# A change to a kernel

A Trainium2 kernel in Tile. Each change is traced through the code before it is run; then its result is given, and at the end why.

## The inputs

From the reference program:

~~~python
D_MODEL = 1024
BATCH = 1
SEQ = 2048
DEPTH = 1
CHUNK = 64
N_META = 16
N_MIXERS = 4
NORM_EPS = 1e-6
S5_GROUP = 16
S5_GROUPS = D_MODEL // S5_GROUP
S5_STATE = 64
S5_DT_MIN = 1e-3
S5_DT_MAX = 1e-1
RG_WIDTH = (4 * D_MODEL // 3) // 64 * 64
RG_BLOCKS = 16
RG_BLOCK = RG_WIDTH // RG_BLOCKS
RG_CONV = 4
RG_C = 8.0
SB_HEADS = 16
SB_HEAD_DIM = D_MODEL // SB_HEADS
SB_QBLOCK = 128
HG_HEADS = 8
HG_HEAD_DIM = D_MODEL // HG_HEADS
HG_BLOCK = math.gcd(CHUNK, N_META)
D_FF = (8 * D_MODEL // 3 + 127) // 128 * 128
FFN_CONV = 3
kernel_name = 'hybrid_streaming_encoder'
_first_inputs = setup_inputs
_narrow_inputs = setup_inputs
~~~

The reference program's inputs, by name, type and shape:

~~~text
x: float32 [1, 2048, 1024]
meta_tokens: float32 [16, 1024]
norm_mix: float32 [1, 1024]
norm_ffn: float32 [1, 1024]
s5_w_in: float32 [1, 1024, 1024]
s5_lam_re: float32 [1, 64, 64]
s5_lam_im: float32 [1, 64, 64]
s5_log_dt: float32 [1, 64]
s5_b_re: float32 [1, 64, 64, 16]
s5_b_im: float32 [1, 64, 64, 16]
s5_c_re: float32 [1, 64, 16, 64]
s5_c_im: float32 [1, 64, 16, 64]
s5_d: float32 [1, 1024]
s5_w_glu: float32 [1, 1024, 2048]
rg_w_in: float32 [0, 1024, 2688]
rg_conv_w: float32 [0, 4, 1344]
rg_conv_b: float32 [0, 1344]
rg_w_a: float32 [0, 16, 84, 84]
rg_b_a: float32 [0, 1344]
rg_w_i: float32 [0, 16, 84, 84]
rg_b_i: float32 [0, 1344]
rg_lambda: float32 [0, 1344]
rg_w_out: float32 [0, 1344, 1024]
sb_w_qkv: float32 [0, 1024, 3072]
sb_q_norm: float32 [0, 64]
sb_k_norm: float32 [0, 64]
sb_w_out: float32 [0, 1024, 1024]
hg_w_in: float32 [0, 1024, 4096]
hg_gamma: float32 [1, 1024]
hg_o_norm: float32 [0, 1024]
hg_w_out: float32 [0, 1024, 1024]
ffn_w_up: float32 [1, 1024, 5632]
ffn_conv_w: float32 [1, 3, 5632]
ffn_conv_b: float32 [1, 5632]
ffn_w_down: float32 [1, 2816, 1024]
~~~

## The kernel

This version passes the check below.

~~~python
import itertools
import math
from contextlib import ExitStack
import concourse.bass as bass
import concourse.tile as tile
from concourse import mybir
from concourse.masks import make_identity
from concourse._compat import with_exitstack
F16 = mybir.dt.float16
F32 = mybir.dt.float32
AF = mybir.ActivationFunctionType
ALU = mybir.AluOpType
P = 128
D = 1024
DK = 8
T = 16
NCB = 8
G = 8
FF = 2816
NF = 22
EPS = 1e-6
WS = 16.0
YS = 0.25
GS = 64.0
AS = 1.0 / 16.0
def _split(v, bits):
    m, e = math.frexp(v)
    return math.ldexp(math.floor(m * 2.0 ** bits), e - bits)
TWO_PI = 2.0 * math.pi
CW1 = _split(TWO_PI, 10)
CW2 = _split(TWO_PI - CW1, 10)
CW3 = TWO_PI - CW1 - CW2
RND = 1.5 * 2.0 ** 23
PI_IN = 3.1415925
@with_exitstack
def tile_kernel(ctx: ExitStack, tc: tile.TileContext, x, meta, norm_mix, norm_ffn, w_in, lam_re, lam_im, log_dt,
                b_re, b_im, c_re, c_im, d_skip, w_glu, w_up, conv_w, conv_b, w_down, out):
    nc = tc.nc
    V, A, PE, PO, SY = nc.vector, nc.scalar, nc.tensor, nc.gpsimd, nc.sync
    x3 = x[0].rearrange("(k t) d -> t k d", t=T)
    o3 = out[0].rearrange("(k t) d -> t k d", t=T)
    const = ctx.enter_context(tc.tile_pool(name="const", bufs=1))
    dram = ctx.enter_context(tc.tile_pool(name="dram", bufs=1, space=bass.MemoryType.DRAM))
    ident = const.tile([P, P], F32, name="ident")
    make_identity(nc, ident)
    mhalf = const.tile([P, 1], F32, name="mhalf")
    V.memset(mhalf, -0.5)
    gains = const.tile([P, 16], F32, name="gains")
    cwt = const.tile([P, 4, 44], F32, name="cwt")
    yd = dram.tile([T, P, D], F32, name="yd")
    ymd = dram.tile([P, 2, NCB], F32, name="ymd")
    h1d = dram.tile([T, P, D], F32, name="h1d")
    def rstd_of(pool, ss, n, nm):
        ms = pool.tile([P, 1], F32, tag="ms", bufs=4, name=f"ms{nm}")
        PO.tensor_scalar(ms[:n], ss[:n], 1.0 / D, EPS, op0=ALU.mult, op1=ALU.add)
        r = pool.tile([P, 1], F32, tag="rs", bufs=4, name=f"rs{nm}")
        PO.tensor_tensor(r[:n], ms[:n], mhalf[:n], op=ALU.pow)
        return r
    def mm3(ps, sh, sl, mh, ml, first, last):
        PE.matmul(out=ps, lhsT=sh, rhs=mh, start=first, stop=False)
        PE.matmul(out=ps, lhsT=sh, rhs=ml, start=False, stop=False)
        PE.matmul(out=ps, lhsT=sl, rhs=mh, start=False, stop=last)
    ctx.enter_context(tc.manual_schedule())
    psum = ctx.enter_context(tc.tile_pool(name="psum", bufs=2, space=bass.MemoryType.PSUM))
    cl = ctx.enter_context(ExitStack())
    big = cl.enter_context(tc.tile_pool(name="big", bufs=1))
    gl = cl.enter_context(tc.tile_pool(name="gl", bufs=1))
    wg, yT, gps, wg_eng = [], {}, {}, [PO]
    def alloc_wg():
        wg.extend(big.tile([P, DK, 2 * D], F16, tag=f"big{i}", name=f"wg{i}") for i in range(2))
    def split_wg(i, pool, tag, bufs):
        dk, hh = divmod(i, 2)
        cs_ = slice(D * hh, D * hh + D)
        st = pool.tile([P, D], F32, tag=tag, bufs=bufs, name=f"gst{dk}_{hh}")
        PO.dma_start(out=st, in_=w_glu[0, dk * P:(dk + 1) * P, cs_])
        yield
        if wg_eng[0] is V:
            A.activation(wg[0][:, dk, cs_], st, AF.Copy, scale=GS)
            V.scalar_tensor_tensor(wg[1][:, dk, cs_], st, GS, wg[0][:, dk, cs_], op0=ALU.mult, op1=ALU.subtract)
        else:
            A.activation(st, st, AF.Copy, scale=GS)
            A.copy(wg[0][:, dk, cs_], st)
            PO.tensor_tensor(wg[1][:, dk, cs_], st, wg[0][:, dk, cs_], op=ALU.subtract)
    yts = {}
    def load_y(t, tile_of, d0=0, d1=DK):
        yts[t] = tile_of("yt", [P, D], F32, f"yt{t}_{d0}")
        SY.dma_start(out=yts[t][:, 0:P * (d1 - d0)], in_=yd[t, :, P * d0:P * d1])
    def prep_y(t, tile_of, d0=0, d1=DK):
        w = P * (d1 - d0)
        if t not in yT:
            yT[t] = gl.tile([P, 2, DK, P], F16, tag="yT", bufs=2, name=f"yT_{t}")
        yt = yts.pop(t)
        yh = [tile_of("yh", [P, D], F16, f"yh{t}_{d0}_{i}") for i in range(2)]
        A.activation(yh[0][:, 0:w], yt[:, 0:w], AF.Copy, scale=YS)
        V.scalar_tensor_tensor(yh[1][:, 0:w], yt[:, 0:w], YS, yh[0][:, 0:w], op0=ALU.mult, op1=ALU.subtract)
        for i in range(2):
            SY.dma_start_transpose(out=yT[t][:, i, d0:d1], in_=yh[i][:, 0:w])
    def glu_mm(t, d0=0, d1=DK):
        if t not in gps:
            tags = ("u", "u", "v", "v") if t % 2 == 0 else ("t", "t", "y", "y")
            gps[t] = [psum.tile([P, 512], F32, tag=tags[i], name=f"g{t}_{i}") for i in range(4)]
        for dk in range(d0, d1):
            for (a, b) in ((0, 0), (0, 1), (1, 0)):
                for o in range(4):
                    PE.matmul(out=gps[t][o], lhsT=yT[t][:, a, dk], rhs=wg[b][:, dk, 512 * o:512 * o + 512],
                              start=(dk == 0 and a + b == 0), stop=(dk == DK - 1 and a == 1))
    with ExitStack() as c2:
        ld = c2.enter_context(tc.tile_pool(name="ld", bufs=2, side="right"))
        s5 = c2.enter_context(tc.tile_pool(name="s5", bufs=1, side="right"))
        hnT = [big.tile([P, DK, T, P], F16, tag=f"big{i}", name=f"hnT{i}") for i in range(2)]
        hmT = [big.tile([P, DK, T], F16, name=f"hmT{i}") for i in range(2)]
        hl = s5.tile([P, 2, 2, D], F16, tag="yf", name="hl")
        junk = s5.tile([P, D], F32, tag="Toep", name="junk")
        xslots = {}
        def load_x(r, eng):
            if r == T:
                xt = s5.tile([P, D], F32, tag="tmp", name="xm")
            elif r < 3 or r >= 13:
                tag, bufs = (("S", 2), ("S", 2), ("Z", 1))[r if r < 3 else r - 13]
                xt = s5.tile([P, D], F32, tag=tag, bufs=bufs, name=f"xt{r}")
            else:
                if r % 2:
                    tag, bufs = (("Win", 1), ("CA", 2), ("CA", 2), ("U", 2), ("U", 2))[(r - 3) // 2]
                    xslots[r // 2] = s5.tile([P, 2, D], F32, tag=tag, bufs=bufs, name=f"xs{r}")
                xt = xslots[(r - 1) // 2 if r % 2 == 0 else r // 2][:, 1 - r % 2]
            n = P if r < T else T
            eng.dma_start(out=xt[:n], in_=x3[T - 1 - r] if r < T else meta)
            return xt
        def norm_a(r, xt):
            n = P if r < T else T
            ss = ld.tile([P, 1], F32, tag="ss", bufs=4, name=f"ss{r}")
            A.activation(junk[:n], xt[:n], AF.Square, accum_out=ss[:n])
            return rstd_of(ld, ss, n, f"a{r}")
        def norm_b(r, xt, rs):
            n = P if r < T else T
            hi, lo = hl[:n, r % 2, 0], hl[:n, r % 2, 1]
            A.activation(hi, xt[:n], AF.Copy, scale=rs[:n])
            V.scalar_tensor_tensor(lo, xt[:n], rs[:n], hi, op0=ALU.mult, op1=ALU.subtract)
            for t, s in zip(hnT if r < T else hmT, (hi, lo)):
                SY.dma_start_transpose(out=t[:, :, r, :] if r < T else t, in_=s)
        NG = NCB * G
        pre = s5.tile([P, NG, T + 1], F32, name="pre")
        pim = s5.tile([P, NG, T + 1], F32, name="pim")
        coef = s5.tile([P, 4, NG], F32, name="coef")
        asc = s5.tile([P, 7, 2, 32], F32, name="asc")
        sgn = const.tile([P, 1], F32, name="sgn")
        eye = const.tile([P, T], F32, name="eye")
        ddg = s5.tile([P, NCB, T], F32, name="ddg")
        def setup_load():
            gst = ld.tile([16, P], F32, tag="gst", bufs=1, name="gst")
            SY.dma_start(out=gst[0:8], in_=norm_mix[0].rearrange("(a p) -> a p", p=P))
            SY.dma_start(out=gst[8:16], in_=norm_ffn[0].rearrange("(a p) -> a p", p=P))
            return gst
        def setup(gst):
            tg = psum.tile([P, 512], F32, tag="t", name="tg")
            PE.transpose(out=tg[:, 0:16], in_=gst, identity=ident[:16, :16])
            V.tensor_scalar(gains[:, 0:8], tg[:, 0:8], WS, None, op0=ALU.mult)
            V.tensor_copy(gains[:, 8:16], tg[:, 8:16])
        def zero_kd():
            zero = ld.tile([P, 7 * T], F32, tag="zero", bufs=1, name="zero")
            V.memset(zero, 0.0)
            for i in range(2):
                SY.dma_start(out=kd[i].rearrange("h g x -> (h g) x")[:, 0:7 * T], in_=zero)
        def params():
            V.memset(sgn[0:64], 1.0)
            V.memset(sgn[64:128], -1.0)
            lst = ld.tile([64, 2, 2, 64], F32, tag="lst", bufs=1, name="lst")
            for i, l in enumerate((lam_re, lam_im)):
                for c in range(2):
                    A.dma_start(out=lst[:, i, c], in_=l[0])
            ldt = ld.tile([64, 1], F32, tag="ldt", bufs=1, name="ldt")
            A.dma_start(out=ldt, in_=log_dt.rearrange("a g -> g a"))
            def tmp(nm):
                t = ld.tile([P, NG], F32, tag=f"q_{nm}", bufs=1, name=f"q_{nm}")
                return t
            ee, mag, n, s, hs, co, abm = (tmp(v) for v in ("ee", "mag", "n", "s", "hs", "co", "abm"))
            V.memset(ee, math.e)
            dt = ld.tile([64, 1], F32, tag="dt", bufs=1, name="dt")
            yield
            PO.tensor_tensor(dt, ee[:64, 0:1], ldt, op=ALU.pow)
            yield
            zst = ld.tile([64, 2, 2, 64], F32, tag="zst", bufs=1, name="zst")
            V.tensor_scalar(zst, lst, dt, None, op0=ALU.mult)
            yield
            lam = ld.tile([P, 4, NG], F32, tag="lam", bufs=1, name="lam")
            tl = psum.tile([P, 4, NG], F32, tag="t", name="tl")
            for j, src in enumerate((lst, zst)):
                for i in range(2):
                    PE.transpose(out=tl[:, 2 * j + i], in_=src[:, i].rearrange("g c p -> g (c p)"),
                                 identity=ident[:64, :64])
            V.tensor_copy(lam, tl)
            lr, li, z, an = (lam[:, i] for i in range(4))
            dcol = ld.tile([P, NCB], F32, tag="dcol", bufs=1, name="dcol")
            SY.dma_start(out=dcol, in_=d_skip[0].rearrange("(cb c) -> c cb", c=P))
            yield
            for i in range(16):
                PO.tensor_tensor(mag[:, 4 * i:4 * i + 4], ee[:, 4 * i:4 * i + 4], z[:, 4 * i:4 * i + 4], op=ALU.pow)
                if i % 2:
                    yield
            V.tensor_reduce(eye, ident.rearrange("p (g h) -> p h g", h=T), axis=mybir.AxisListType.X, op=ALU.add)
            V.tensor_scalar(n, an, 1.0 / TWO_PI, RND, op0=ALU.mult, op1=ALU.add)
            V.tensor_tensor(ddg, dcol.unsqueeze(2).to_broadcast([P, NCB, T]),
                            eye.unsqueeze(1).to_broadcast([P, NCB, T]), op=ALU.mult)
            V.tensor_scalar(n, n, -RND, None, op0=ALU.add)
            for cst in (CW1, CW2, CW3):
                V.scalar_tensor_tensor(an, n, -cst, an, op0=ALU.mult, op1=ALU.add)
            V.tensor_scalar(an, an, PI_IN, -PI_IN, op0=ALU.min, op1=ALU.max)
            yield
            A.activation(s, an, AF.Sin)
            A.activation(hs, an, AF.Sin, scale=0.5)
            den, t1, t2, cr, ci = (tmp(v) for v in ("den", "t1", "t2", "cr", "ci"))
            V.memset(pre[:, :, 0], 1.0)
            V.memset(pim[:, :, 0], 0.0)
            V.tensor_tensor(t1, lr, lr, op=ALU.mult)
            V.tensor_tensor(t2, li, li, op=ALU.mult)
            V.tensor_tensor(den, t1, t2, op=ALU.add)
            V.reciprocal(den, den)
            yield
            ar, ai = pre[:, :, 1], pim[:, :, 1]
            V.tensor_tensor(co, hs, hs, op=ALU.mult)
            V.tensor_scalar(co, co, -2.0, 1.0, op0=ALU.mult, op1=ALU.add)
            V.tensor_tensor(ai, mag, s, op=ALU.mult)
            V.tensor_tensor(ar, mag, co, op=ALU.mult)
            V.tensor_scalar(abm, ar, -1.0, None, op0=ALU.add)
            yield
            V.tensor_tensor(t1, abm, lr, op=ALU.mult)
            V.tensor_tensor(t2, ai, li, op=ALU.mult)
            V.tensor_tensor(s, ai, lr, op=ALU.mult)
            V.tensor_tensor(co, abm, li, op=ALU.mult)
            V.tensor_tensor(t1, t1, t2, op=ALU.add)
            V.tensor_tensor(s, s, co, op=ALU.subtract)
            V.tensor_tensor(cr, t1, den, op=ALU.mult)
            V.tensor_tensor(ci, s, den, op=ALU.mult)
            V.tensor_copy(coef[:, 0], cr)
            V.tensor_scalar(coef[:, 1], ci, sgn, -1.0, op0=ALU.mult, op1=ALU.mult)
            V.tensor_scalar(coef[:, 2], cr, sgn, -1.0, op0=ALU.mult, op1=ALU.mult)
            V.tensor_copy(coef[:, 3], ci)
            yield
            m = 1
            while m < T:
                a_ = slice(1, m + 1)
                b_ = slice(m + 1, 2 * m + 1)
                sh = [P, NG, m]
                cr_, ci_ = (t[:, :, m:m + 1].to_broadcast(sh) for t in (pre, pim))
                w = [s5.tile([P, 2, NG, 8], F32, tag="wit", bufs=2, name=f"pw{m}_{i}") for i in range(2)]
                w = [w[i // 2][:, i % 2] for i in range(4)]
                V.tensor_tensor(w[0][:, :, :m], pre[:, :, a_], cr_, op=ALU.mult)
                V.tensor_tensor(w[1][:, :, :m], pim[:, :, a_], ci_, op=ALU.mult)
                V.tensor_tensor(w[2][:, :, :m], pre[:, :, a_], ci_, op=ALU.mult)
                V.tensor_tensor(w[3][:, :, :m], pim[:, :, a_], cr_, op=ALU.mult)
                V.tensor_tensor(pre[:, :, b_], w[0][:, :, :m], w[1][:, :, :m], op=ALU.subtract)
                V.tensor_tensor(pim[:, :, b_], w[2][:, :, :m], w[3][:, :, :m], op=ALU.add)
                m *= 2
                yield
            ta = psum.tile([P, 512], F32, tag="t", name="ta")
            for i, t in enumerate((pre, pim)):
                for e in range(2):
                    PE.matmul(out=ta[64 * e:64 * e + 64, 32 * i:32 * i + 32], lhsT=ident[:, 0:64],
                              rhs=t.rearrange("p (q e) t -> p e q t", e=2)[:, e, :, T], start=True, stop=True)
            V.tensor_copy(asc[:, 0].rearrange("p a b -> p (a b)"), ta[:, 0:64])
            yield
            for l in range(6):
                r0, i0 = asc[:, l, 0], asc[:, l, 1]
                t3 = ld.tile([P, 32], F32, tag="t3", bufs=1, name=f"t3_{l}")
                t4 = ld.tile([P, 32], F32, tag="t4", bufs=1, name=f"t4_{l}")
                V.tensor_tensor(t3, r0, r0, op=ALU.mult)
                V.tensor_tensor(t4, i0, i0, op=ALU.mult)
                V.scalar_tensor_tensor(asc[:, l + 1, 1], r0, 2.0, i0, op0=ALU.mult, op1=ALU.mult)
                V.tensor_tensor(asc[:, l + 1, 0], t3, t4, op=ALU.subtract)
                if l % 2:
                    yield
        kd = [dram.tile([T, G, 23 * T], F32, name=f"kd{i}") for i in range(2)]
        ud = [dram.tile([T, P, P + 1], F32, name=f"ud{i}") for i in range(3)]
        wv = w_in[0].rearrange("(dk p) n -> p dk n", p=P)
        wt, U = {}, {}
        def load_win(cb):
            if 0 < cb < 3:
                st = s5.tile([P, DK, P], F32, tag="wit", bufs=2, name=f"wst{cb}")
            else:
                st = ld.tile([P, DK, P], F32, tag="wst", bufs=1, name=f"wst{cb}")
            SY.dma_start(out=st, in_=wv[:, :, cb * P:(cb + 1) * P])
            return st
        def split_win(cb, st):
            wp = ld.tile([P, 2, DK, 16, 8], F16, tag="win", bufs=3, name=f"win{cb}")
            ws = [wp[:, i] for i in range(2)]
            for dk in range(DK):
                src = st[:, dk].rearrange("p (g h) -> p h g", h=16)
                A.activation(ws[0][:, dk], src, AF.Copy, scale=gains[:, dk:dk + 1])
                V.scalar_tensor_tensor(ws[1][:, dk], src, gains[:, dk:dk + 1], ws[0][:, dk], op0=ALU.mult,
                                       op1=ALU.subtract)
                yield
            wt[cb] = [t.rearrange("p dk h g -> p dk (h g)") for t in ws]
        um = {}
        ump = {}
        def emit_u_meta(cbs):
            ps = psum.tile([P, len(cbs), T], F32, tag="t", name=f"um{cbs[0]}")
            for i, cb in enumerate(cbs):
                wh, wl = wt[cb]
                for dk in range(DK):
                    mm3(ps[:, i], wh[:, dk], wl[:, dk], hmT[0][:, dk], hmT[1][:, dk], dk == 0, dk == DK - 1)
                ump[cb] = ps[:, i]
        def evict_u_meta(cb):
            um[cb] = s5.tile([P, T], F32, tag="um", bufs=3, name=f"ums{cb}")
            A.activation(um[cb], ump.pop(cb)[:, ::-1], AF.Copy, scale=1.0 / WS)
        done = set()
        ups = {}
        utags = "uuyyv"
        def emit_u(cb, q, part=None, w=1, tag=0, dks=range(DK)):
            wh, wl = wt[cb]
            if (cb, q) not in ups:
                ups[cb, q] = psum.tile([P, 4, P], F32, tag=utags[tag], name=f"u{cb}_{q}")
            ps = ups[cb, q]
            r = slice(0, 4) if part is None else slice(part, part + w)
            rr = slice(4 * q + r.start, 4 * q + r.stop)
            for dk in dks:
                mm3(ps[:, r], wh[:, dk], wl[:, dk], hnT[0][:, dk, rr], hnT[1][:, dk, rr], dk == 0, dk == DK - 1)
        def evict_u(cb, q):
            if cb not in um:
                if cb not in ump:
                    emit_u_meta([cb])
                evict_u_meta(cb)
            tag = "us" if cb > 2 or len(done) > 11 else ("us", "us", "sta", "stb")[len(done) % 4]
            us = s5.tile([P, 4, P + 1], F32, tag=tag, bufs=2 if tag == "us" else 1, name=f"us{cb}_{q}")
            PO.tensor_copy(us[:, :, 0:1], um[cb][:, 4 * q:4 * q + 4].unsqueeze(2))
            A.activation(us[:, :, 1:P + 1], ups.pop((cb, q)), AF.Copy, scale=1.0 / WS)
            SY.dma_start(out=ud[cb % 3][4 * q:4 * q + 4].rearrange("r c k -> c r k"), in_=us)
            done.add((cb, q))
        def load_u(cb):
            U[cb] = s5.tile([P, 2, G, P + 1], F32, tag="U", bufs=2, name=f"U{cb}")
            for f in range(2):
                SY.dma_start(out=U[cb][:, f], in_=ud[cb % 3][8 * f:8 * f + 8].rearrange(
                    "r (h g) k -> (r h) g k", g=G))
        Win, CA, Toep, Bb, Z, S, WI, CS, KS = {}, {}, {}, {}, {}, {}, {}, {}, {}
        def load_bc(cb, eng=PO):
            gs = slice(G * cb, G * cb + G)
            xs = []
            for i in range(2):
                t = s5.tile([P, G, T], F32, tag=f"X{i}", name=f"X{i}_{cb}")
                for c, b in enumerate((b_re, b_im) if i == 0 else (b_im, b_re)):
                    eng.dma_start(out=t[64 * c:64 * c + 64], in_=b[0, gs].rearrange("g p h -> p g h"))
                xs.append(t)
            ct = s5.tile([P, 3, 64], F32, tag="ct", name=f"ct{cb}")
            for i, cc in enumerate((c_re, c_im, c_re)):
                eng.dma_start(out=ct[:, i], in_=cc[0, gs].rearrange("g h p -> (g h) p"))
            return xs, ct
        def gen_b(cb, xs):
            gs = slice(G * cb, G * cb + G)
            cf = [coef[:, i, gs].unsqueeze(2).to_broadcast([P, G, T]) for i in range(4)]
            bb = s5.tile([P, G + 1, T], F32, tag="bb", bufs=2, name=f"bb{cb}")
            bs = s5.tile([P, G, T], F32, tag="bs", name=f"bs{cb}")
            t1 = s5.tile([P, G, T], F32, tag="bt1", name=f"bt1_{cb}")
            t2 = s5.tile([P, G, T], F32, tag="bt2", name=f"bt2_{cb}")
            V.memset(bb[:, G], 0.0)
            V.tensor_tensor(t1, xs[0], cf[0], op=ALU.mult)
            V.tensor_tensor(t2, xs[1], cf[1], op=ALU.mult)
            yield
            V.tensor_tensor(bb[:, 0:G], t1, t2, op=ALU.add)
            yield
            V.tensor_tensor(t1, xs[1], cf[2], op=ALU.mult)
            V.tensor_tensor(t2, xs[0], cf[3], op=ALU.mult)
            yield
            V.tensor_tensor(bs, t1, t2, op=ALU.subtract)
            yield
            Bb[cb] = bb
            WI[cb] = []
            sh = [P, G, 8, T]
            for f in range(2):
                wit = s5.tile([P, G, 8, T], F32, tag="wit", bufs=2, name=f"wit{cb}_{f}")
                tm = s5.tile([P, G, 8, T], F32, tag="tmp", name=f"wtm{cb}_{f}")
                ts_ = slice(8 * f, 8 * f + 8)
                V.tensor_tensor(wit, pre[:, gs, ts_].unsqueeze(3).to_broadcast(sh),
                                bb[:, 0:G].unsqueeze(2).to_broadcast(sh), op=ALU.mult)
                yield
                V.tensor_tensor(tm, pim[:, gs, ts_].unsqueeze(3).to_broadcast(sh),
                                bs.unsqueeze(2).to_broadcast(sh), op=ALU.mult)
                yield
                V.tensor_tensor(wit, wit, tm, op=ALU.add)
                WI[cb].append(wit)
                yield
        def transp(cb):
            win = s5.tile([P, 2, G, P], F32, tag="Win", name=f"Win{cb}")
            for f in range(2):
                for gq in range(2):
                    pt = psum.tile([P, 4, P], F32, tag="t", name=f"wt{cb}_{f}_{gq}")
                    for i in range(4):
                        PE.transpose(out=pt[:, i], in_=WI[cb][f][:, 4 * gq + i].rearrange("p a b -> p (a b)"),
                                     identity=ident)
                    A.copy(win[:, f, 4 * gq:4 * gq + 4], pt)
            Win[cb] = win
        def transp_c(cb, ct):
            pc = psum.tile([P, 2, P], F32, tag="t", name=f"pc{cb}")
            for i in range(2):
                PE.transpose(out=pc[:, i], in_=ct[:, i:i + 2].rearrange("p a b -> p (a b)"), identity=ident)
            cs = s5.tile([P, 2, G, T], F32, tag="cs", name=f"cs{cb}")
            A.activation(cs[:, 0].rearrange("p a b -> p (a b)"), pc[:, 0], AF.Copy, scale=sgn)
            A.activation(cs[:, 1].rearrange("p a b -> p (a b)"), pc[:, 1], AF.Copy, scale=-1.0)
            CS[cb] = cs
        def gen_c(cb):
            cs = CS[cb]
            ca = s5.tile([P, G, T + 1, T], F32, tag="CA", bufs=2, name=f"CA{cb}")
            sh = [P, 4, T + 1, T]
            for gh in range(2):
                g4 = slice(4 * gh, 4 * gh + 4)
                gg = slice(G * cb + 4 * gh, G * cb + 4 * gh + 4)
                tm = s5.tile([P, 4, T + 1, T], F32, tag="tmp", name=f"ctm{cb}_{gh}")
                V.tensor_tensor(ca[:, g4], pre[:, gg].unsqueeze(3).to_broadcast(sh),
                                cs[:, 0, g4].unsqueeze(2).to_broadcast(sh), op=ALU.mult)
                yield
                V.tensor_tensor(tm, pim[:, gg].unsqueeze(3).to_broadcast(sh),
                                cs[:, 1, g4].unsqueeze(2).to_broadcast(sh), op=ALU.mult)
                yield
                V.tensor_tensor(ca[:, g4], ca[:, g4], tm, op=ALU.add)
                yield
            CA[cb] = ca
        def emit_k(cb):
            ca = CA[cb]
            kp = psum.tile([P, 2, 256], F32, tag="t", name=f"kp{cb}")
            bf = Bb[cb].rearrange("p g h -> p (g h)")
            for b in range(2):
                for i in range(4):
                    g = 4 * b + i
                    PE.matmul(out=kp[32 * i:32 * i + 32, b], lhsT=bf[:, 16 * g:16 * g + 32],
                              rhs=ca[:, g, 0:T].rearrange("p a b -> p (a b)"), start=True, stop=False)
                for i in range(4):
                    g = 4 * b + i
                    w = min(32, P - 16 * g)
                    PE.matmul(out=kp[32 * i:32 * i + w, b, 0:T], lhsT=ident[:, 16 * g:16 * g + w], rhs=ddg[:, cb],
                              start=False, stop=True)
            ks = s5.tile([P, 2, 256], F32, tag="ks", name=f"ks{cb}")
            A.copy(ks, kp)
            k_ = kd[cb % 2]
            for i in range(4):
                SY.dma_start(out=k_.rearrange("h (b i) x -> i h b x", i=4)[i, :, :, 7 * T:],
                             in_=ks[32 * i:32 * i + 16])
        def load_toep(cb):
            k_ = kd[cb % 2]
            tp = s5.tile([P, G, 256], F32, tag="Toep", name=f"Toep{cb}")
            for r in range(8):
                SY.dma_start(out=tp[16 * r:16 * r + 16], in_=k_[:, :, 16 * r:16 * r + 256])
            Toep[cb] = tp
        def emit_v(cb):
            s = s5.tile([P, 4, 2, P], F32, tag="S", bufs=2, name=f"S{cb}")
            for q2 in range(2):
                vp = psum.tile([P, 2, 2, P], F32, tag="v", name=f"vp{cb}_{q2}")
                for q in range(2):
                    for c in range(2):
                        for f in range(2):
                            for e in range(2):
                                g = 4 * q2 + 2 * q + e
                                PE.matmul(out=vp[64 * e:64 * e + 64, q, c],
                                          lhsT=Win[cb][:, f, g, 64 * c:64 * c + 64], rhs=U[cb][:, f, g, 0:P],
                                          start=(f == 0), stop=(f == 1))
                A.copy(s[:, 2 * q2:2 * q2 + 2].rearrange("p a b c -> p (a b c)"),
                       vp.rearrange("p a b c -> p (a b c)"))
            S[cb] = s
        def cstep(cb, l, dst, src, n, nm):
            s = S[cb]
            sh = [P, 4, 2, n]
            fr, fi = (asc[:, l, i, 4 * cb:4 * cb + 4].unsqueeze(2).unsqueeze(3).to_broadcast(sh) for i in range(2))
            ta = s5.tile([P, 4, 2, 64], F32, tag="sta", name=f"sta{nm}")
            tb = s5.tile([P, 4, 2, 64], F32, tag="stb", name=f"stb{nm}")
            V.tensor_tensor(ta[:, :, :, :n], s[:, :, :, src], fr, op=ALU.mult)
            V.tensor_tensor(tb[:, :, :, :n], s[:, :, :, src], fi, op=ALU.mult)
            yield
            V.tensor_tensor(s[:, :, :, dst], s[:, :, :, dst], ta[:, :, :, :n], op=ALU.add)
            yield
            V.tensor_tensor(s[:, :, 0, dst], s[:, :, 0, dst], tb[:, :, 1, :n], op=ALU.subtract)
            V.tensor_tensor(s[:, :, 1, dst], s[:, :, 1, dst], tb[:, :, 0, :n], op=ALU.add)
            yield
        def scan(cb):
            for l in range(3):
                st = 1 << l
                n = P // (2 * st)
                yield from cstep(cb, l, slice(2 * st - 1, P, 2 * st), slice(st - 1, P - st, 2 * st), n, f"{cb}u{l}")
            for k in range(4):
                dd = 1 << k
                n = 16 - dd
                yield from cstep(cb, 3 + k, slice(8 * dd + 7, P, 8), slice(7, P - 8 * dd, 8), n, f"{cb}k{k}")
            for l in (2, 1, 0):
                st = 1 << l
                n = P // (2 * st) - 1
                yield from cstep(cb, l, slice(3 * st - 1, P, 2 * st), slice(2 * st - 1, P - st, 2 * st), n,
                                 f"{cb}d{l}")
        def emit_z(cb):
            z = s5.tile([P, G, P], F32, tag="Z", name=f"Z{cb}")
            for c in range(2):
                for e in range(2):
                    SY.dma_start(out=z.rearrange("p (q e) k -> p e q k", e=2)[64 * c:64 * c + 64, e],
                                 in_=S[cb][64 * e:64 * e + 64, :, c])
            Z[cb] = z
        def emit_y(cb, mid=None):
            u, tp, ca, z = U[cb], Toep[cb], CA[cb], Z[cb]
            mp = psum.tile([P, 2], F32, tag="y", name=f"mp{cb}")
            for b in range(2):
                for f in range(2):
                    c0 = 224 if f == 0 else 96
                    for i in range(4):
                        g = 4 * b + i
                        PE.matmul(out=mp[32 * i:32 * i + 32, b:b + 1], lhsT=tp[:, g, c0:c0 + 32],
                                  rhs=u[:, 1 - f, g, 0:1], start=(f == 0), stop=(f == 1))
            mf = s5.tile([P, 2], F32, tag="mf", name=f"mf{cb}")
            A.activation(mf, mp, AF.Gelu_apprx_tanh)
            SY.dma_start(out=ymd[:, :, cb], in_=mf)
            yf = s5.tile([P, T, G, T], F32, tag="yf", name=f"yf{cb}")
            for gp in range(4):
                yp = psum.tile([P, 2, 256], F32, tag="y", name=f"yp{cb}_{gp}")
                for i in range(2):
                    g = 2 * gp + i
                    PE.matmul(out=yp[:, i], lhsT=u[:, 1, g, 1:P + 1], rhs=tp[:, g], start=True, stop=False)
                    PE.matmul(out=yp[:, i, P:256], lhsT=u[:, 0, g, 1:P + 1], rhs=tp[:, g, 0:P], start=False, stop=False)
                    PE.matmul(out=yp[:, i], lhsT=z[:, g], rhs=ca[:, g, 1:T + 1].rearrange("p a b -> p (a b)"),
                              start=False, stop=True)
                A.activation(yf[:, :, 2 * gp:2 * gp + 2].rearrange("p t g h -> p g t h"),
                             yp.rearrange("p g (t h) -> p g t h", h=T), AF.Gelu_apprx_tanh)
                if mid:
                    mid(gp)
            SY.dma_start(out=yd[0:T, :, cb * P:(cb + 1) * P].rearrange("t k c -> k t c"),
                         in_=yf.rearrange("p t g h -> p t (g h)"))
        def drive(*gens):
            gens = list(gens)
            while gens:
                for g in list(gens):
                    if next(g, 0) == 0:
                        gens.remove(g)
        cst = s5.tile([44, 4, P], F32, tag="ks", name="cst")
        def load_cst():
            for i in range(4):
                src = conv_w[0, i] if i < 3 else conv_b[0]
                SY.dma_start(out=cst[:, i], in_=src.rearrange("(a p) -> a p", p=P))
        par = params()
        seq = [0, 1, T] + list(range(2, T))
        xt, na = {}, {}
        xt[0] = load_x(0, SY)
        ws = {0: load_win(0)}
        gst = setup_load()
        next(par)
        for r in seq[1:3]:
            xt[r] = load_x(r, SY)
        ws[1] = load_win(1)
        xt[2] = load_x(2, SY)
        ws[2] = load_win(2)
        xt[3] = load_x(3, SY)
        next(par)
        na[0] = norm_a(0, xt[0])
        setup(gst)
        na[1] = norm_a(1, xt[1])
        plan = {0: "s", 1: "s", 2: "s", 3: "su", 5: ("h04", "h14", "h24"), 7: ("h06", "h16", "h26"), 8: ("e00", "e10"),
                9: ("e20",), 11: ("m022", "m123"), 12: ("e01", "e11", "e21", "m220"), 13: ("w",),
                14: (), 15: ("m031", "b", "e02", "e12", "e22", "e03", "l", "m132", "t", "m233", "x",
                              "p", "e13", "e23")}
        psteps = {**{i: 1 for i in range(0, 11)}, 11: 1, 12: 2, 13: 1, 14: 1, 15: 1, 16: 1}
        for i, r in enumerate(seq):
            if i + 2 < len(seq):
                r2 = seq[i + 2]
                na[r2] = norm_a(r2, xt[r2])
            norm_b(r, xt.pop(r), na.pop(r))
            if i + 5 < len(seq):
                xt[seq[i + 5]] = load_x(seq[i + 5], A)
            if i < 3:
                drive(split_win(i, ws.pop(i)))
            if r == 5:
                bc = load_bc(0, SY)
            if r == 6:
                zero_kd()
                load_cst()
            for _ in range(psteps.get(i, 0)):
                next(par, 0)
            for e in plan.get(r, ()):
                if e == "s":
                    for cb in range(min(3, r + 1)):
                        for part in range(r + 1) if r == cb else (r,):
                            emit_u(cb, 0, part=part, tag=cb)
                elif e == "u":
                    emit_u_meta([0, 1, 2])
                elif e[0] == "h":
                    for part in (int(e[2]) % 4,):
                        emit_u(int(e[1]), 1, part=part, w=2, tag=(3, 4, 0)[int(e[1])])
                elif e == "p":
                    drive(par)
                elif e == "b":
                    drive(gen_b(0, bc[0]))
                elif e == "t":
                    transp_c(0, bc[1])
                    transp(0)
                elif e == "w":
                    ws[3] = load_win(3)
                elif e == "x":
                    drive(split_win(3, ws.pop(3)))
                elif e == "l":
                    load_u(0)
                elif e[0] == "m":
                    emit_u(int(e[1]), int(e[2]), tag=int(e[3]))
                else:
                    evict_u(int(e[1]), int(e[2]))
        quads = [(cb, q) for cb in range(3, NCB) for q in range(4)]
        takes = [3, 3, 3, 3, 4, 4, 0, 0]
        wn = 4
        emit_v(0)
        tcv = psum.tile([P, 4, 44], F32, tag="t", name="tcv")
        for i in range(4):
            PE.transpose(out=tcv[:, i], in_=cst[:, i], identity=ident[:44, :44])
        V.tensor_scalar(cwt[:, 0:3], tcv[:, 0:3], 1.0 / GS, None, op0=ALU.mult)
        V.tensor_copy(cwt[:, 3], tcv[:, 3])
        bcn = load_bc(1)
        wgs = []
        NY = 6
        def s5_tile(kind, shape, dt, nm):
            if kind == "yt" and nm[2] == "0":
                return ld.tile(shape, dt, tag="wst", bufs=1, name=nm)
            tag, bufs = ("us", 2) if kind == "yh" else ("U", 2)
            return s5.tile(shape, dt, tag=tag, bufs=bufs, name=nm)
        def wg_load(i):
            wgs.append(split_wg(i, ld, "win", 3))
            next(wgs[i])
        def wg_split(i0, i1, eng=PO):
            for i in range(i0, i1):
                wg_eng[0] = eng
                next(wgs[i], 0)
                if i + 3 < 16:
                    wg_load(i + 3)
        for p in range(NCB - 1):
            take = quads[:takes[p]]
            quads = quads[takes[p]:]
            pen = p + 2 == NCB
            def uq(i, dks=range(DK)):
                if i < len(take):
                    emit_u(*take[i], dks=dks)
                    if DK - 1 in dks:
                        evict_u(*take[i])
            ct = bcn[1]
            if pen:
                alloc_wg()
                for i in range(3):
                    wg_load(i)
            fills = [gen_c(p), gen_b(p + 1, bcn[0])]
            if wn < NCB:
                fills.append(split_win(wn, load_win(wn)))
                wn += 1
            if p:
                emit_y(p - 1)
            fills = itertools.chain(*fills)
            for _ in range(4):
                next(fills)
            drive(fills, scan(p))
            transp_c(p + 1, ct)
            uq(0)
            load_u(p + 1)
            emit_k(p)
            uq(1)
            load_toep(p)
            emit_z(p)
            if pen:
                wg_split(0, 4)
                load_y(0, s5_tile, 0, NY)
                prep_y(0, s5_tile, 0, NY)
            transp(p + 1)
            uq(2, range(0, 4))
            emit_v(p + 1)
            if pen:
                wg_split(4, 6)
                glu_mm(0, 0, 3)
            else:
                bcn = load_bc(p + 2)
            uq(2, range(4, DK))
            uq(3)
        p = NCB - 1
        drive(gen_c(p))
        emit_k(p)
        emit_y(p - 1, lambda i: wg_split(6 + i, 7 + i))
        load_toep(p)
        drive(scan(p))
        emit_z(p)
        load_y(1, s5_tile, 0, NY)
        wg_split(10, 2 * NY)
        glu_mm(0, 3, NY)
        prep_y(1, s5_tile, 0, NY)
        wg_split(2 * NY, 16, V)
        emit_y(p)
    hn2 = ctx.enter_context(tc.tile_pool(name="hn2", bufs=1, side="right"))
    h2T = [hn2.tile([P, DK, T, P], F16, name=f"h2T{i}") for i in range(2)]
    m2T = hn2.tile([P, DK, 4], F16, name="m2T")
    fw = ctx.enter_context(tc.tile_pool(name="fw", bufs=2, side="right"))
    wseq = []
    for kb in range(2):
        wseq += [("u", f + NF * ab) for f in range(NF) for ab in range(2)]
        wseq += [("d", f) for r in range(2) for f in range(NF)]
    wst, whl = {}, {}
    def w_load(i):
        if i < len(wseq):
            kind, c = wseq[i]
            wst[i] = fw.tile([P, D], F32, tag="wst", name=f"fst{i}")
            if kind == "u":
                SY.dma_start(out=wst[i].rearrange("p (dk n) -> p dk n", n=P),
                             in_=w_up[0].rearrange("(dk p) n -> p dk n", p=P)[:, :, c * P:(c + 1) * P])
            else:
                SY.dma_start(out=wst[i], in_=w_down[0, c * P:(c + 1) * P])
    def w_split(i):
        if i < len(wseq):
            w_load(i + 1)
            st = wst.pop(i)
            t = fw.tile([P, 2, D], F16, tag="whl", bufs=3, name=f"fhl{i}")
            A.activation(t[:, 0], st, AF.Copy, scale=GS)
            V.scalar_tensor_tensor(t[:, 1], st, GS, t[:, 0], op0=ALU.mult, op1=ALU.subtract)
            whl[i] = t
    with ExitStack() as c3:
        gp = c3.enter_context(tc.tile_pool(name="gp", bufs=2, side="right"))
        x2 = {}
        def load_x2(t):
            if t < T:
                x2[t] = gp.tile([P, D], F32, tag="x2", name=f"x2_{t}")
                PO.dma_start(out=x2[t], in_=x3[t])
        def glu_post(t):
            pt, xt = gps.pop(t), x2.pop(t)
            sg = gp.tile([P, D], F32, tag="sg", bufs=1, name=f"sg{t}")
            h1 = gp.tile([P, D], F32, tag="h1", name=f"h1_{t}")
            ss = gp.tile([P, 1], F32, tag="ss", name=f"ss2_{t}")
            for o in range(2):
                cs_ = slice(512 * o, 512 * o + 512)
                A.activation(sg[:, cs_], pt[2 + o], AF.Sigmoid, scale=1.0 / (GS * YS))
                V.scalar_tensor_tensor(sg[:, cs_], pt[o], 1.0 / (GS * YS), sg[:, cs_], op0=ALU.mult, op1=ALU.mult)
                V.tensor_tensor(h1[:, cs_], sg[:, cs_], xt[:, cs_], op=ALU.add)
            SY.dma_start(out=h1d[t], in_=h1)
            A.activation(sg, h1, AF.Square, accum_out=ss)
            rs = rstd_of(gp, ss, P, f"b{t}")
            hn = gp.tile([P, D], F32, tag="hn", bufs=1, name=f"hn{t}")
            hl = gp.tile([P, 2, D], F16, tag="hl", name=f"hl{t}")
            V.scalar_tensor_tensor(hn, h1, rs, gfr, op0=ALU.mult, op1=ALU.mult)
            A.copy(hl[:, 0], hn)
            V.tensor_tensor(hl[:, 1], hn, hl[:, 0], op=ALU.subtract)
            for i in range(2):
                SY.dma_start_transpose(out=h2T[i][:, :, t, :], in_=hl[:, i])
        ytm, xm = (gp.tile(sh, F32, tag=nm, bufs=1, name=nm) for sh, nm in (([P, 2, DK], "ytm"), ([16, P], "xm")))
        def meta_load():
            for b in range(2):
                for tt in range(2):
                    SY.dma_start(out=ytm[64 * b:64 * b + 64, tt],
                                 in_=ymd.rearrange("(i t h) b cb -> b t i h cb", t=2, h=16)[b, tt])
            SY.dma_start(out=xm, in_=meta[14:16].rearrange("t (c p) -> (t c) p", p=P))
        def glu_meta():
            ym = gp.tile([P, DK, 2, 2], F16, tag="ym", bufs=1, name="ym")
            ytr = ytm.rearrange("p t c -> p c t")
            A.activation(ym[:, :, 0], ytr, AF.Copy, scale=YS)
            V.scalar_tensor_tensor(ym[:, :, 1], ytr, YS, ym[:, :, 0], op0=ALU.mult, op1=ALU.subtract)
            pm = psum.tile([P, 16, 4], F32, tag="u", name="gm")
            for o in range(16):
                for dk in range(DK):
                    PE.matmul(out=pm[:, o], lhsT=wg[0][:, dk, P * o:P * o + P],
                              rhs=ym[:, dk].rearrange("p a t -> p (a t)"), start=dk == 0, stop=False)
                for dk in range(DK):
                    PE.matmul(out=pm[:, o, 0:2], lhsT=wg[1][:, dk, P * o:P * o + P], rhs=ym[:, dk, 0], start=False,
                              stop=dk == DK - 1)
            px = psum.tile([P, 16], F32, tag="v", name="pxm")
            PE.transpose(out=px, in_=xm, identity=ident[:16, :16])
            gm = gp.tile([P, 16, 4], F32, tag="gms", bufs=1, name="gms")
            A.activation(gm, pm, AF.Copy, scale=1.0 / (GS * YS))
            gs = gp.tile([P, 16, 2], F32, tag="gss", bufs=1, name="gss")
            V.tensor_tensor(gs, gm[:, :, 0:2], gm[:, :, 2:4], op=ALU.add)
            hm = gp.tile([P, DK, 2], F32, tag="hm", bufs=1, name="hm")
            sq = gp.tile([P, DK, 2], F32, tag="sq", bufs=1, name="sqm")
            A.activation(sq, gs[:, 8:16], AF.Sigmoid)
            V.tensor_tensor(hm, gs[:, 0:8], sq, op=ALU.mult)
            V.tensor_tensor(hm, hm, px.rearrange("p (t c) -> p c t", t=2), op=ALU.add)
            V.tensor_tensor(sq, hm, hm, op=ALU.mult)
            sm = gp.tile([P, 2], F32, tag="sm", bufs=1, name="sm")
            V.tensor_reduce(sm, sq.rearrange("p c t -> p t c"), axis=mybir.AxisListType.X, op=ALU.add)
            one = gp.tile([P, P], F32, tag="sg", bufs=1, name="one")
            V.memset(one, 1.0)
            pr = psum.tile([P, 2], F32, tag="v", name="prm")
            PE.matmul(out=pr, lhsT=one, rhs=sm, start=True, stop=True)
            rm = gp.tile([P, 2], F32, tag="rm", bufs=1, name="rm")
            V.tensor_scalar(rm, pr, 1.0 / D, EPS, op0=ALU.mult, op1=ALU.add)
            PO.tensor_tensor(rm, rm, mhalf.to_broadcast([P, 2]), op=ALU.pow)
            V.tensor_tensor(hm, hm, rm.unsqueeze(1).to_broadcast([P, DK, 2]), op=ALU.mult)
            V.tensor_tensor(hm, hm, gains[:, 8:16].unsqueeze(2).to_broadcast([P, DK, 2]), op=ALU.mult)
            A.copy(m2T[:, :, 0:2], hm)
            V.tensor_tensor(m2T[:, :, 2:4], hm, m2T[:, :, 0:2], op=ALU.subtract)
        def gp_tile(kind, shape, dt, nm):
            return gp.tile(shape, dt, tag=kind, name=nm)
        gfr = gp.tile([P, D], F32, tag="gfr", bufs=1, name="gfr")
        PO.dma_start(out=gfr, in_=norm_ffn.to_broadcast([P, D]))
        for t in range(2):
            load_y(t, gp_tile, NY, DK)
        load_x2(0)
        load_x2(1)
        glu_mm(1, 0, NY)
        for t in range(2):
            prep_y(t, gp_tile, NY, DK)
        load_y(2, gp_tile)
        for t in range(2):
            glu_mm(t, NY, DK)
        prep_y(2, gp_tile)
        load_y(3, gp_tile)
        meta_load()
        glu_post(0)
        for t in range(1, T):
            if t + 1 < T:
                load_x2(t + 1)
                if t > 1:
                    prep_y(t + 1, gp_tile)
                    if t + 2 < T:
                        load_y(t + 2, gp_tile)
            glu_post(t)
            if t + 1 < T:
                glu_mm(t + 1)
            if t == 2:
                glu_meta()
            if t == T - 2:
                w_load(0)
                w_split(0)
    cl.close()
    fa = ctx.enter_context(tc.tile_pool(name="fa", bufs=1))
    fp = ctx.enter_context(tc.tile_pool(name="fp", bufs=2, side="right"))
    act = [fa.tile([P, NF, T, 64], F16, name=f"act{i}") for i in range(2)]
    halo = fa.tile([P, 44, 2], F32, name="halo")
    tagc = itertools.cycle("uuvvttyy")
    hus, pus = {}, {}
    def up_mm(kb, i, hf):
        kind, c = wseq[i]
        w = whl[i].rearrange("p a (dk n) -> p a dk n", n=P)
        pp = psum.tile([P, 8, 64], F32, tag=next(tagc), name=f"pu{i}_{hf}")
        js, ks_ = slice(8 * hf, 8 * hf + 8), slice(64 * kb, 64 * kb + 64)
        for dk in range(DK):
            mm3(pp, w[:, 0, dk], w[:, 1, dk], h2T[0][:, dk, js, ks_], h2T[1][:, dk, js, ks_], dk == 0, dk == DK - 1)
        pus[i, hf] = pp
    def up_halo(kb, i, hu):
        c = wseq[i][1]
        w = whl[i].rearrange("p a (dk n) -> p a dk n", n=P)
        pm = psum.tile([P, 4], F32, tag=next(tagc), name=f"pm{i}")
        for dk in range(DK):
            PE.matmul(out=pm, lhsT=w[:, 0, dk], rhs=m2T[:, dk], start=dk == 0, stop=False)
        for dk in range(DK):
            PE.matmul(out=pm[:, 0:2], lhsT=w[:, 1, dk], rhs=m2T[:, dk, 0:2], start=False, stop=dk == DK - 1)
        t4 = fp.tile([P, 4], F32, tag="t4", name=f"t4_{i}")
        A.copy(t4, pm)
        PO.tensor_tensor(hu[:, 0:2, 0], t4[:, 0:2], t4[:, 2:4], op=ALU.add)
    def up_conv(kb, i, hu):
        c = wseq[i][1]
        ab = c // NF
        y = fp.tile([P, T, 64], F32, tag=f"y{ab}", bufs=1, name=f"y{i}")
        for hf in range(2):
            o = slice(8 * hf, 8 * hf + 8)
            pp = pus.pop((i, hf))
            A.copy(hu[:, 2 + 8 * hf:10 + 8 * hf], pp)
            A.activation(y[:, o], pp, AF.Identity, bias=cwt[:, 3, c:c + 1], scale=cwt[:, 2, c:c + 1])
        A.copy(hu[:, 0:2, 1:64], hu[:, 16:18, 0:63])
        if kb == 0:
            PO.tensor_copy(halo[:, c], hu[:, 16:18, 63])
        V.scalar_tensor_tensor(y, hu[:, 1:17], cwt[:, 1, c:c + 1], y, op0=ALU.mult, op1=ALU.add)
        V.scalar_tensor_tensor(y, hu[:, 0:16], cwt[:, 0, c:c + 1], y, op0=ALU.mult, op1=ALU.add)
        if ab == 0:
            A.activation(y, y, AF.Silu)
        return y
    wi = 0
    for kb in range(2):
        late = []
        def up_act(f, ya, yb):
            V.scalar_tensor_tensor(yb, ya, AS, yb, op0=ALU.mult, op1=ALU.mult)
            A.copy(act[0][:, f], yb)
            V.tensor_tensor(act[1][:, f], yb, act[0][:, f], op=ALU.subtract)
        def up_rest(i):
            c = wseq[i][1]
            hu = fp.tile([P, 18, 64], F32, tag=f"hu{c // NF}", bufs=1, name=f"hu{i}")
            if kb == 0:
                up_halo(kb, i, hu)
            else:
                PO.tensor_copy(hu[:, 0:2, 0], halo[:, c])
            whl.pop(i)
            return up_conv(kb, i, hu)
        ys = []
        n0 = 0
        if kb == 0:
            n0 = 2
            for i in range(n0):
                if i:
                    w_split(i)
                up_mm(kb, i, 0)
        for n in range(2 * NF):
            i = wi + n
            if n + 1 >= n0:
                w_split(i + 1)
            for hf in range(n < n0, 2):
                up_mm(kb, i, hf)
            ys.append(up_rest(i))
            if n % 2:
                if n < 2 * NF - 1:
                    up_act(n // 2, *ys)
                else:
                    late = ys
                ys = []
        wi += 2 * NF
        for r in range(2):
            po = [psum.tile([P, 512], F32, tag="uuvvttyy"[i], name=f"po{kb}_{r}_{i}") for i in range(8)]
            hr = {}
            def load_hr(t4):
                j0 = 8 * r + 2 * t4
                hr[t4] = fp.tile([P, D], F32, tag="hr", bufs=4, name=f"hr{kb}_{r}_{t4}")
                for jj in range(2):
                    PO.dma_start(out=hr[t4][64 * jj:64 * jj + 64], in_=h1d[j0 + jj, 64 * kb:64 * kb + 64])
            for t4 in range(4):
                load_hr(t4)
            def down_mm(f, t4, n2):
                w = whl[wi + f]
                js = slice(8 * r + 2 * t4, 8 * r + 2 * t4 + 2)
                a0, a1 = (act[i][:, f, js].rearrange("p a b -> p (a b)") for i in range(2))
                cs_ = slice(512 * n2, 512 * n2 + 512)
                mm3(po[2 * t4 + n2], a0, a1, w[:, 0, cs_], w[:, 1, cs_], f == 0, f == NF - 1)
            for f in range(NF - 2):
                w_split(wi + f + 1)
                if f == 0 and late:
                    up_act(NF - 1, *late)
                    late = []
                for t4 in range(4):
                    for n2 in range(2):
                        down_mm(f, t4, n2)
                whl.pop(wi + f)
            w_split(wi + NF - 1)
            for t4 in range(4):
                for n2 in range(2):
                    for f in range(NF - 2, NF):
                        down_mm(f, t4, n2)
                if t4 == 0:
                    w_split(wi + NF)
            wi += NF
            for t4 in range(4):
                j0 = 8 * r + 2 * t4
                h = hr.pop(t4)
                for n2 in range(2):
                    cs_ = slice(512 * n2, 512 * n2 + 512)
                    V.scalar_tensor_tensor(h[:, cs_], po[2 * t4 + n2], 1.0 / (GS * AS), h[:, cs_], op0=ALU.mult,
                                           op1=ALU.add)
                for jj in range(2):
                    A.dma_start(out=o3[j0 + jj, 64 * kb:64 * kb + 64], in_=h[64 * jj:64 * jj + 64])
_INS = ['x', 'meta_tokens', 'norm_mix', 'norm_ffn', 's5_w_in', 's5_lam_re', 's5_lam_im', 's5_log_dt', 's5_b_re',
        's5_b_im', 's5_c_re', 's5_c_im', 's5_d', 's5_w_glu', 'ffn_w_up', 'ffn_conv_w', 'ffn_conv_b', 'ffn_w_down']
_OUTS = [((1, 2048, 1024), 'float32')]
def kernel(**inputs):
    import numpy as _np
    import concourse.bacc as _bacc
    import concourse.tile as _tile
    from concourse import mybir as _mybir
    from concourse.bass_utils import run_bass_kernel_spmd as _run
    nc = _bacc.Bacc("TRN2", target_bir_lowering=False, num_devices=1)
    arrays, args = {}, []
    for name in _INS:
        a = _np.ascontiguousarray(inputs[name])
        arrays[f"in_{name}_dram"] = a
        args.append(nc.dram_tensor(f"in_{name}_dram", a.shape, _mybir.dt.from_np(a.dtype), kind="ExternalInput").ap())
    for i, (shape, dtype) in enumerate(_OUTS):
        dt = _mybir.dt.from_np(_np.dtype(dtype))
        args.append(nc.dram_tensor(f"out_{i}_dram", shape, dt, kind="ExternalOutput").ap())
    with _tile.TileContext(nc) as tc:
        tile_kernel(tc, *args)
    r = _run(nc, [arrays], core_ids=[0])
    got = tuple(r.results[0][f"out_{i}_dram"] for i in range(len(_OUTS)))
    return got[0]
~~~

## The check

Each version is built for the chip and then run in the instruction-level simulator with its race detector on. The run must end, and the outputs must be finite and agree with the reference within bounds. A version can fail by a data race, a semaphore race, a deadlock, NaN or inf, wrong values, a read of memory that it has not written, or a refusal by the build. The simulator fills memory that was never written with NaN and refuses most reads of bytes that still belong to an earlier tile. Tile gives a tile its slot at its first write; tiles of one tag take their slots in the order in which the code first writes them, while other ready work may be reordered; a deadlock over slots is found when the kernel is built.

## Change 1, to the kernel above

~~~diff
--- before.py
+++ after.py
@@ -438,10 +438,10 @@
             for r in range(8):
                 SY.dma_start(out=tp[16 * r:16 * r + 16], in_=k_[:, :, 16 * r:16 * r + 256])
             Toep[cb] = tp
-        def emit_v(cb):
+        def emit_v(cb, tag="v"):
             s = s5.tile([P, 4, 2, P], F32, tag="S", bufs=2, name=f"S{cb}")
             for q2 in range(2):
-                vp = psum.tile([P, 2, 2, P], F32, tag="v", name=f"vp{cb}_{q2}")
+                vp = psum.tile([P, 2, 2, P], F32, tag=tag, name=f"vp{cb}_{q2}")
                 for q in range(2):
                     for c in range(2):
                         for f in range(2):
@@ -603,7 +603,7 @@
         V.tensor_copy(cwt[:, 3], tcv[:, 3])
         bcn = load_bc(1)
         wgs = []
-        NY = 6
+        NY = (5, 7)
         def s5_tile(kind, shape, dt, nm):
             if kind == "yt" and nm[2] == "0":
                 return ld.tile(shape, dt, tag="wst", bufs=1, name=nm)
@@ -632,12 +632,15 @@
                 alloc_wg()
                 for i in range(3):
                     wg_load(i)
+                load_y(0, s5_tile, 0, NY[0])
             fills = [gen_c(p), gen_b(p + 1, bcn[0])]
             if wn < NCB:
                 fills.append(split_win(wn, load_win(wn)))
                 wn += 1
             if p:
                 emit_y(p - 1)
+            if pen:
+                fills.append(prep_y(0, s5_tile, 0, NY[0]) for _ in range(1))
             fills = itertools.chain(*fills)
             for _ in range(4):
                 next(fills)
@@ -649,33 +652,32 @@
             uq(1)
             load_toep(p)
             emit_z(p)
-            if pen:
-                wg_split(0, 4)
-                load_y(0, s5_tile, 0, NY)
-                prep_y(0, s5_tile, 0, NY)
             transp(p + 1)
             uq(2, range(0, 4))
-            emit_v(p + 1)
             if pen:
-                wg_split(4, 6)
-                glu_mm(0, 0, 3)
-            else:
+                wg_split(0, 2)
+                glu_mm(0, 0, 1)
+            emit_v(p + 1, "t" if pen else "v")
+            if p + 2 < NCB:
                 bcn = load_bc(p + 2)
             uq(2, range(4, DK))
             uq(3)
         p = NCB - 1
         drive(gen_c(p))
+        wg_split(2, 4)
         emit_k(p)
-        emit_y(p - 1, lambda i: wg_split(6 + i, 7 + i))
+        glu_mm(0, 1, 2)
+        drive(scan(p))
+        emit_y(p - 1, lambda i: wg_split(4 + i, 5 + i))
         load_toep(p)
-        drive(scan(p))
         emit_z(p)
-        load_y(1, s5_tile, 0, NY)
-        wg_split(10, 2 * NY)
-        glu_mm(0, 3, NY)
-        prep_y(1, s5_tile, 0, NY)
-        wg_split(2 * NY, 16, V)
+        load_y(1, s5_tile, 0, NY[1])
+        wg_split(8, 10)
+        glu_mm(0, 2, NY[0])
         emit_y(p)
+        prep_y(1, s5_tile, 0, NY[1])
+        for i in range(10, 16):
+            wg_split(i, i + 1, V)
     hn2 = ctx.enter_context(tc.tile_pool(name="hn2", bufs=1, side="right"))
     h2T = [hn2.tile([P, DK, T, P], F16, name=f"h2T{i}") for i in range(2)]
     m2T = hn2.tile([P, DK, 4], F16, name="m2T")
@@ -779,15 +781,15 @@
         gfr = gp.tile([P, D], F32, tag="gfr", bufs=1, name="gfr")
         PO.dma_start(out=gfr, in_=norm_ffn.to_broadcast([P, D]))
         for t in range(2):
-            load_y(t, gp_tile, NY, DK)
+            load_y(t, gp_tile, NY[t], DK)
         load_x2(0)
         load_x2(1)
-        glu_mm(1, 0, NY)
+        glu_mm(1, 0, NY[1])
         for t in range(2):
-            prep_y(t, gp_tile, NY, DK)
+            prep_y(t, gp_tile, NY[t], DK)
         load_y(2, gp_tile)
         for t in range(2):
-            glu_mm(t, NY, DK)
+            glu_mm(t, NY[t], DK)
         prep_y(2, gp_tile)
         load_y(3, gp_tile)
         meta_load()
~~~

### Trace

1. Hunks in order.
 - `emit_v` gains `tag="v"`, which selects the PSUM tag of `vp`.
 - `NY` becomes `(5, 7)`.
 - At p=6 (`pen`), `load_y(0, s5_tile, 0, 5)` moves to the front, before `emit_y(5)`; `prep_y(0)` becomes the last member of the `fills` chain.
 - The old block after `emit_z(6)` goes. `wg_split(0, 2)` and `glu_mm(0, 0, 1)` now precede `emit_v(7, "t")`.
 - Tail: `wg_split(2, 4)`, `emit_k(7)`, `glu_mm(0, 1, 2)`, `scan(7)`, then `emit_y(6)` with splits 4 to 7, `load_toep`, `emit_z`, `load_y(1, .., 0, 7)`, splits 8 and 9, `glu_mm(0, 2, 5)`, `emit_y(7)`, `prep_y(1)`, and splits 10 to 15 on V.
 - The GLU prologue uses `NY[t]`.

2. Does the earlier `load_y(0)` read unwritten DRAM? It reads `yd[0, :, 0:640]`, channel blocks 0 to 4. `emit_y(p - 1)` wrote block 4 at p=5 and blocks 0 to 3 before that. `emit_y(5)`, which follows, writes columns 640:768, disjoint. `yd` is a pool tile, so the read after write is tracked as for any tile. Every byte has a writer earlier in the code.

3. Its slot: the name `yt0_0` has `nm[2] == "0"`, so it takes `ld` tag `wst`, one buffer. The users of that tag are `load_win(0)` and then `load_win(3)` to `load_win(7)`. `wn` starts at 4 and goes up once per p, so block 7 is loaded and split at p=3, and no later `load_win` exists. The slot is 4096 B, the yt tile 4096 B, of which 2560 B are written and read (`0:w`, w=640). No unwritten tail is read.

4. Does the generator expression run, and run once? `fills.append(prep_y(...) for _ in range(1))` gives one lazy item, whose value is None. `chain` visits it after `gen_c(6)` and `gen_b(7)`; the first four `next(fills)` calls fall within `gen_c`, which yields six times. `drive` compares `next(g, 0) == 0`; None is not 0, so the chain continues and then ends. `drive` exhausts it, so `prep_y(0)` is issued before `transp_c(7)` and long before `glu_mm(0, 0, 1)`.

5. `prep_y(0)` takes `yT[0]` (one of two `yT` slots) and two `yh` tiles on tag `us`, two buffers. Could a U eviction still need `us`? `takes` sums 3·4+4·2 = 20, equal to the 20 quads, so the last `evict_u` is at p=5 and p=6 takes none. A yh tile is 2048 B, a us tile 2064 B. The pair for t=1 waits for the transposes of t=0, issued earlier on SY.

6. PSUM: `gps[0]` takes tags `u,u,v,v`, both buffers of each, and keeps them until `glu_post(0)`. If any later instruction ahead of the last `glu_mm(0, ..)` wanted `u` or `v`, the build would find a slot cycle. Later PSUM users: `emit_v(7, "t")`, `emit_k(7)` on `t`, `emit_y(6)` and `emit_y(7)` on `y`, then `gps[1]` on `t,t,y,y`. Neither `u` nor `v` appears. The changed `emit_v` tag is just what avoids the cycle. Before it, the last `u` tiles are evicted at p=5 and the last `v` tiles are vp6, copied by `A.copy` in p=5.

7. `emit_v` on `t`: `vp` is 2·2·128 fp32 = 2048 B, one bank, like the other `t` tiles. The `transp(7)` tiles are evicted by `A.copy` before it. The start flags: for one (q, c), f=0 and f=1 alternate e, which writes partitions 0-63 or 64-127, different quadrants. Groups run one after another within each quadrant, so a clearing start cannot hit an open sum.

8. `gps[0]` accumulation: start only at dk=0 with a+b=0, in four separate banks; the Trainium skill's PSUM page clears bits only in the bank and quadrants written, so the intervening `emit_v`, `emit_k` and `emit_y` matmuls in other banks leave the partial sums. The calls cover dk 0; 1; 2,3,4; then 5,6,7 through `glu_mm(0, NY[0], DK)`. No dk is missed or repeated; stop falls at dk=7.

9. Weights for each call: chunk i has dk=i//2. `wg_split(0, 2)` gives dk 0 before `glu_mm(0, 0, 1)`; (2, 4) gives dk 1 before `glu_mm(0, 1, 2)`; the mid calls i=0..3 split 4 to 7, dk 2 and 3; (8, 10) gives dk 4 before `glu_mm(0, 2, NY[0])`. The V loop splits 10 to 15, dk 5 to 7, before `glu_mm(1, 0, 7)`.

10. Loads: each split i loads i+3, up to 15 at i=12. Three `win` buffers hold i, i+1 and i+2, and generator i ends before i+3 is allocated. `wg_eng[0]` is set before each resume. The `win` weights of U are last read at p=5.

11. `scan(7)` before `emit_y(6)`: scan touches S[7], `asc`, `sta`, `stb`. `emit_y(6)` reads U[6], Toep[6], CA[6], Z[6]. The one-buffer Toep and Z are rewritten by `load_toep(7)` and `emit_z(7)`, still after `emit_y(6)`. CA[7] has the second CA buffer. S[7] is filled by `emit_v(7)` at p=6.

12. `load_y(1, .., 0, 7)` reads blocks 0 to 6; `emit_y(6)` precedes it. Its tag is `U`, and it takes the slot of U[6], whose last reader is that same `emit_y(6)`. U[7] remains for `emit_y(7)`. The SY queue has no instruction waiting on a later one: `emit_z(7)` waits on the scan, `load_y(1)` on blocks already issued.

13. `prep_y(1)` after `emit_y(7)`: nothing reads `yT[1]` until `glu_mm(1, 0, NY[1])`. The yt1 slot stays held meanwhile, and no further U tile is wanted.

14. Prologue: t=0 loads columns 640:1024 and transposes into dk 5:8; t=1 loads 896:1024 into dk 7:8. Is the one-block transpose legal? `yT[1][:, i, 7:8]` is [128, 1, 128], its input [128, 128] fp16: two-byte, 128 partitions, 128 free, offset 7·256 B, 32-byte aligned. The skill's constraints hold; builder treatment of the size-1 dim is in lines not printed. All transposes stay on SY.

15. `load_bc` condition: p ranges 0 to 6, so `p + 2 < NCB` equals not `pen`.

16. Weighing: the riskiest new access is the early hold of `u` and `v` by `gps[0]`, closed by `emit_v(p + 1, "t" if pen else "v")`; next is the size-1 transpose. Every read has its writer earlier and every slot is released by earlier work. The forecast is a pass.

Verdict before the run: it passes the check (chance of passing: 88 in 100).

### Result

The version passed the check.

## Why change 1 passed

A near version deadlocked:

~~~text
DeadlockException: Deadlock detected!
Tile vp7_0_4028 (needed by I-4029, InstMatmult from kernel.py::450) is waiting for a slot of tag 'v' of pool 'psum' (bufs=2); all of that tag's slots are held by g0_2_4013, g0_3_4014.
If the tiles on a line above must be live at the same time, raise bufs= for their tag or give some of them another tag.
  line 953, in kernel: with _tile.TileContext(nc) as tc:
~~~

From that version to this one:

~~~diff
--- before.py
+++ after.py
@@ -439,8 +439,8 @@
                 SY.dma_start(out=tp[16 * r:16 * r + 16], in_=k_[:, :, 16 * r:16 * r + 256])
             Toep[cb] = tp
-        def emit_v(cb):
+        def emit_v(cb, tag="v"):
             s = s5.tile([P, 4, 2, P], F32, tag="S", bufs=2, name=f"S{cb}")
             for q2 in range(2):
-                vp = psum.tile([P, 2, 2, P], F32, tag="v", name=f"vp{cb}_{q2}")
+                vp = psum.tile([P, 2, 2, P], F32, tag=tag, name=f"vp{cb}_{q2}")
                 for q in range(2):
                     for c in range(2):
@@ -658,5 +658,5 @@
                 wg_split(0, 2)
                 glu_mm(0, 0, 1)
-            emit_v(p + 1)
+            emit_v(p + 1, "t" if pen else "v")
             if p + 2 < NCB:
                 bcn = load_bc(p + 2)
~~~

The most breakable place is the early opening of the GLU sums. `glu_mm(0, 0, 1)` now precedes `emit_v(7)`, and its `gps[0]` takes tags `("u", "u", "v", "v")` with `bufs=2`, so every `u` and `v` slot is held until `glu_post(0)` reads the sums. In the passing kernel `emit_v(p + 1)` came before `glu_mm(0, 0, 3)`; that order protected it.

The line that keeps the new order right is `emit_v(p + 1, "t" if pen else "v")`, with `tag=tag` in `emit_v`. The `t` slots cycle freely there: the `transp(7)` tiles leave by `A.copy`, and each `vp` is one 2048 B bank, also drained by `A.copy`. After that, and before `glu_post(0)`, only `t` and `y` are asked for.

The near version differs only in this tag. Its message names the pair: `vp7_0_4028` waits for a slot of `v` while `g0_2_4013` and `g0_3_4014` hold both. Those tiles can only be released after later work that itself needs `vp7_0`: S[7], `scan(7)` and `emit_y(7)` complete the `yd` columns that finish `gps[0]`. The rule, from the message and the code, is that when all slots of its tag are held a tile waits until a holder is released. That version gave no program; the passing one's behaviour on a chip is not run.

The trace in hindsight. The forecast was right. Step 6 decided it: it listed the PSUM tags asked for between the opening of `gps[0]` and `glu_post(0)`, and named the `emit_v` tag as the line that avoids the cycle, which the near version's message bears out. Recounted: `takes` sums to 20, `us` is 2064 B against 2048 B for `yh`, and the `dk` calls cover 0; 1; 2 to 4; 5 to 7. Step 14 left the builder's handling of the one-block transpose into `yT[1][:, i, 7:8]` to unprinted lines; the pass settles that for the build and the simulator, while a chip is not run.

To carry over. When a long-lived PSUM accumulation is opened earlier in a Tile kernel, list every later tile of its tags up to the accumulation's last reader, and check that none is needed to finish that accumulation while all slots are held, nor, under `tc.manual_schedule()`, is written on an engine ahead of the work that finishes or reads it.
